# A change to a kernel

A Trainium2 kernel in Tile. Each change is traced through the code before it is run; then its result is given, and at the end why.

## The inputs

From the reference program:

~~~python
D_MODEL = 2048
BATCH = 1
SEQ = 1024
DEPTH = 1
PLE_DIM = 256
D_MIX = D_MODEL
D_GLA = D_MIX // 2
D_SB = D_MIX - D_GLA
GLA_HEADS = 4
GLA_DK = (D_GLA // 2) // GLA_HEADS
GLA_DV = D_GLA // GLA_HEADS
GLA_GATE_RANK = 16
GLA_TAU = 16.0
GLA_CHUNK = 64
SB_HEADS = 8
SB_DH = D_SB // SB_HEADS
SB_BLOCK = 128
EPS = 1e-6
GLA_QK = GLA_HEADS * GLA_DK
SPLITS = [GLA_QK, GLA_QK, D_GLA, D_GLA, GLA_GATE_RANK, D_SB, D_SB, D_SB, D_SB]
D_IN = sum(SPLITS)
kernel_name = "hybrid_gla_stickbreaking_parallel_heads"
_drawn_inputs = setup_inputs
def setup_inputs(seed: int = 0) -> dict:
    key = jax.random.key(seed)
    ks = jax.random.split(key, 12)
    f32 = jnp.float32
    x = jax.random.normal(ks[0], (BATCH, SEQ, D_MODEL), f32)
    p = jax.random.normal(ks[1], (DEPTH, BATCH, SEQ, PLE_DIM), f32)
    g_pre = 1.0 + 0.02 * jax.random.normal(ks[2], (DEPTH, D_MODEL), f32)
    w_in = jax.random.normal(ks[3], (DEPTH, D_MODEL, D_IN), f32) * D_MODEL ** -0.5
    w_a2 = jax.random.normal(ks[4], (DEPTH, GLA_GATE_RANK, GLA_QK), f32) * GLA_GATE_RANK ** -0.5
    b_a = 0.1 * jax.random.normal(ks[5], (DEPTH, GLA_QK), f32)
    g_gla_head = 1.0 + 0.02 * jax.random.normal(ks[6], (DEPTH, GLA_DV), f32)
    w_out = jax.random.normal(ks[7], (DEPTH, D_MIX, D_MODEL), f32) * D_MIX ** -0.5
    g_post = 1.0 + 0.02 * jax.random.normal(ks[8], (DEPTH, D_MODEL), f32)
    w_ple_gate = jax.random.normal(ks[9], (DEPTH, D_MODEL, D_MODEL), f32) * D_MODEL ** -0.5
    b_ple_gate = 0.02 * jax.random.normal(ks[10], (DEPTH, D_MODEL), f32)
    w_ple_proj = jax.random.normal(ks[11], (DEPTH, PLE_DIM, D_MODEL), f32) * PLE_DIM ** -0.5
    return {"x": x, "p": p, "g_pre": g_pre, "w_in": w_in, "w_a2": w_a2, "b_a": b_a,
            "g_gla_head": g_gla_head, "w_out": w_out, "g_post": g_post,
            "w_ple_gate": w_ple_gate, "b_ple_gate": b_ple_gate, "w_ple_proj": w_ple_proj}
def setup_inputs(seed=0):
    import zlib
    import numpy as np
    out = dict(_drawn_inputs(seed))
    spreads = {}
    factors = {}
    for name, (base, spread) in spreads.items():
        noise = np.random.default_rng([zlib.crc32(name.encode()), seed]).standard_normal(out[name].shape)
        drawn = base * np.exp(spread * noise) if base else spread * noise
        out[name] = __import__('jax').numpy.asarray(drawn.astype(out[name].dtype))
    for name, factor in factors.items():
        out[name] = (out[name] * factor).astype(out[name].dtype)
    return out
~~~

## The kernel

This version passes the check below.

~~~python
from collections import deque
import functools
import heapq
import itertools
import numpy as np
import concourse.bass as bass
from concourse import mybir
from concourse._compat import with_exitstack
F32 = mybir.dt.float32
F32R = mybir.dt.float32r
U8 = mybir.dt.uint8
U16 = mybir.dt.uint16
AF = mybir.ActivationFunctionType
ALU = mybir.AluOpType
P = 128
D = 2048
T = 1024
HT = 512
KT = D // P
HALVES = (0, 1)
GLA_HEADS = 4
SB_HEADS = 8
DK = 128
TAU = 16.0
EPS = 1e-6
PLE = 256
LEVELS = (64, 32, 16, 8, 4, 2, 1)
OFF_GQ, OFF_GK, OFF_GV, OFF_GG, OFF_LR = 0, 512, 1024, 2048, 3072
OFF_SQ, OFF_SK, OFF_SV, OFF_SG = 3088, 4112, 5136, 6160
def unit_offsets():
    offs = []
    for h in range(GLA_HEADS):
        offs += [OFF_GK + P * h, OFF_GQ + P * h, OFF_GV + 2 * P * h, OFF_GV + 2 * P * h + P]
    for h in range(SB_HEADS):
        offs += [OFF_SK + P * h, OFF_SQ + P * h, OFF_SV + P * h]
    offs += [OFF_GG + P * n for n in range(8)]
    offs += [OFF_SG + P * n for n in range(8)]
    return offs
N_UNITS = len(unit_offsets())
GATE0 = 40
EARLY_GATES = 4
LATE_SOLO = 2
SOLO = 3
RATE_GLA = 1.0
W0, W1, W2 = 3, 6, 1
RATE_SB = 0.9
W3 = 10
V_MID, V_END, VW = ("X", "X"), ("E", "E"), 3
L1, L2, PERIOD = 8, 8, 5
D0, D1, D2 = 42, 10, 5
@with_exitstack
def layer(ctx, tc, xT, w_in, w_lr, w_a2, b_a, g_pre, g_head, w_out, g_post,
          w_g, b_g, w_p, pT, ident, masks, sel_in, out):
    nc = tc.nc
    V, A, G, PE = nc.vector, nc.scalar, nc.gpsimd, nc.tensor
    dma = nc.sync.dma_start
    dma2 = nc.sync.dma_start
    const = ctx.enter_context(tc.tile_pool(name="const", bufs=1))
    act = ctx.enter_context(tc.tile_pool(name="act", bufs=1))
    wpool = ctx.enter_context(tc.tile_pool(name="w", bufs=4))
    dram = ctx.enter_context(tc.tile_pool(name="dram", bufs=1, space=bass.MemoryType.DRAM))
    psum = ctx.enter_context(tc.tile_pool(name="psum", bufs=1, space=bass.MemoryType.PSUM))
    serial = [0]
    def nm(base):
        serial[0] += 1
        return f"{base}_{serial[0]}"
    def ps(tag):
        bufs = {"dn": 4, "z": 2, "t": 1, "o": 1}[tag]
        return psum.tile([P, HT], F32, tag=tag, name=nm(tag), bufs=bufs)
    def load_const(ap, dt=F32):
        t = const.tile(list(ap.shape), dt, name=nm("c"))
        dma(t, ap)
        return t
    def mm(o, lhsT, rhs, start, stop):
        PE.matmul(o, lhsT, rhs, start=start, stop=stop)
    def f(t):
        return t.bitcast(F32)
    A.preload_act_table_set("natural_log_exp_and_others")
    gpre_s = load_const(g_pre)
    ones_r = const.tile([P, P], F32R, name="ones_r")
    def split(hi, lo, src, eng=None):
        A.activation(hi, src, AF.Copy)
        (eng or V).tensor_tensor(lo, src, f(hi), op=ALU.subtract)
    def raw_tile():
        return wpool.tile([P, HT], F32, tag="raw", name=nm("raw"), bufs=2)
    new_raw = [raw_tile]
    turn_raw = [0]
    lo_eng = [V]
    def wload(src):
        n = src.shape[-1]
        with tc.high_priority(offset=700):
            raw = new_raw[turn_raw[0] % len(new_raw)]()
            turn_raw[0] += 1
            hi = wpool.tile([P, HT], F32R, tag="hi", name=nm("hi"))
            lo = wpool.tile([P, HT], F32R, tag="lo", name=nm("lo"))
            dma(raw[:, :n], src)
            split(hi[:, :n], lo[:, :n], raw[:, :n], lo_eng[turn_raw[0] % len(lo_eng)])
        return hi, lo
    def act_pair(hf, k):
        return (act.tile([P, HT], F32R, tag=f"h{hf}_{k}", name=nm("ah")),
                act.tile([P, HT], F32R, tag=f"l{hf}_{k}", name=nm("al")))
    def dense(wsrc, acts, halves, evac):
        out_ps = {hf: ps("dn") for hf in halves}
        for q in range(KT // 4):
            hi, lo = wload(wsrc[q])
            for kk in range(4):
                k = 4 * q + kk
                sl = slice(kk * P, (kk + 1) * P)
                for hf in halves:
                    ah, al = acts[hf][k]
                    mm(out_ps[hf], hi[:, sl], ah, k == 0, False)
                    mm(out_ps[hf], lo[:, sl], ah, False, False)
                    mm(out_ps[hf], hi[:, sl], al, False, k == KT - 1)
                if k < KT - 1:
                    step()
        for hf in halves:
            with tc.high_priority(offset=300):
                evac(hf, out_ps[hf])
        step()
    urgent, jobs = deque(), deque()
    rate = [0.0, 0.0]
    def advance(queue):
        while queue:
            if next(queue[0], None) is not None:
                return True
            queue.popleft()
        return False
    def step():
        advance(urgent)
        rate[0] += rate[1]
        while rate[0] >= 1.0:
            rate[0] -= 1.0
            advance(jobs)
    def column_sums(z, src, hi, lo):
        split(hi, lo, src)
        mm(z, ones_r, hi, True, False)
        mm(z, ones_r, lo, False, True)
    def rsqrt_mean(acc, n, dst, new):
        z = ps("z")
        column_sums(z, acc, new(F32R), new(F32R))
        a, y, t = new(), new(), new()
        V.tensor_scalar(a, z, 1.0 / n, EPS, op0=ALU.mult, op1=ALU.add)
        A.activation(y, a, AF.Ln)
        A.activation(y, y, AF.Exp, scale=-0.5)
        V.tensor_tensor(t, y, y, op=ALU.mult)
        V.tensor_tensor(t, t, a, op=ALU.mult)
        V.tensor_scalar(t, t, -0.5, 1.5, op0=ALU.mult, op1=ALU.add)
        V.tensor_tensor(dst, y, t, op=ALU.mult)
    def new_rstd(hf):
        return const.tile([P, HT], F32, tag=f"rstd{hf}", name=nm("rstd"))
    rstd = {}
    def U(n):
        return [w_in[n, q] for q in range(4)]
    x_act = {hf: [None] * KT for hf in HALVES}
    acc = {}
    lr_ps = {0: ps("t"), 1: ps("o")}
    first = [{hf: ps("dn") for hf in HALVES} for _ in range(2)]
    with tc.tile_pool(name="start", bufs=1) as sp:
        ones = sp.tile([P, P], F32, name="ones")
        V.memset(ones, 1.0)
        V.tensor_copy(ones_r, ones)
        warm = ps("z")
        for _ in range(14):
            mm(warm[:, :P], ones, ones, True, True)
        lr_raw = sp.tile([P, KT, 16], F32, name="lr_raw")
        lr_w = sp.tile([P, KT, 32], F32, name="lr_w")
        dma(lr_raw, w_lr)
        G.memset(lr_w, 0.0)
        V.tensor_tensor(lr_w[:, :, :16], lr_raw,
                        gpre_s.rearrange("p (k o) -> p k o", o=1).to_broadcast([P, KT, 16]), op=ALU.mult)
        raws = {hf: [] for hf in HALVES}
        for q in range(4):
            w = [wload(w_in[n, q]) for n in range(2)]
            for kk in range(4):
                k = 4 * q + kk
                sl = slice(kk * P, (kk + 1) * P)
                for hf in HALVES:
                    raw = sp.tile([P, HT], F32, tag="xraw", name=nm("xraw"), bufs=12)
                    dma(raw, xT[hf, k])
                    raws[hf].append(raw)
                    ah, al = act_pair(hf, k)
                    x_act[hf][k] = (ah, al)
                    A.activation(ah, raw, AF.Copy, scale=gpre_s[:, k:k + 1])
                    V.scalar_tensor_tensor(al, raw, gpre_s[:, k:k + 1], f(ah), op0=ALU.mult,
                                           op1=ALU.subtract)
                    if k == 0:
                        acc[hf] = sp.tile([P, HT], F32, name=f"acc{hf}")
                        A.activation(acc[hf], raw, AF.Square)
                    else:
                        sq = sp.tile([P, HT], F32, tag=f"sq{hf}", name=nm("sq"), bufs=2)
                        A.activation(sq, raw, AF.Square)
                        (V if hf == 0 else G).tensor_tensor(acc[hf], sq, acc[hf], op=ALU.add)
                    for n in range(2):
                        mm(first[n][hf], w[n][0][:, sl], ah, k == 0, False)
                        mm(first[n][hf], w[n][1][:, sl], ah, False, False)
                        mm(first[n][hf], w[n][0][:, sl], al, False, k == KT - 1)
                    if kk == 3:
                        for g in range(4):
                            PE.matmul(lr_ps[hf][32 * g:32 * g + 32], lr_w[:, 4 * q + g], raws[hf][4 * q + g],
                                      start=q == 0, stop=q == 3, tile_position=(0, 32 * g))
        idn, gpost_s, bg_s, ba_s, ghead_s = (load_const(a) for a in (ident, g_post, b_g, b_a, g_head))
        with tc.high_priority(offset=1000):
            for hf in HALVES:
                rstd[hf] = new_rstd(hf)
                rsqrt_mean(acc[hf], D, rstd[hf],
                           lambda dt=F32: sp.tile([P, HT], dt, tag="rs", name=nm("rs"), bufs=5))
    o_d = [[dram.tile([P, HT], F32, name=f"o_d{n}_{hf}") for hf in HALVES] for n in range(KT)]
    og_d = [[dram.tile([P, HT], F32, name=f"og_d{n}_{hf}") for hf in HALVES] for n in range(KT)]
    with tc.tile_pool(name="att", bufs=1, reuse_waits="tile") as ap:
        BUFS = {"u": 12, "E": 2, "X": 2, "s": 2, "q": 1, "v": 1, "b": 1, "st": 2, "o": 1, "eb": 4}
        GLA_BUFS = {"a2": 1, "a2h": 1, "a2c": 1, "lr": 1, "kt": 1, "o2": 1, "mask": 1}
        SB_BUFS = {"E2": 2, "s2": 2}
        own = [tc.tile_pool(name="gla", bufs=1, reuse_waits="tile")]
        own.append(own[0].__enter__())
        def to_sb():
            own[0].__exit__(None, None, None)
            own[0] = tc.tile_pool(name="sb", bufs=1, reuse_waits="tile")
            own[1] = own[0].__enter__()
        def at(tag, shape=(P, HT), dt=F32):
            pool, bufs = (ap, BUFS[tag]) if tag in BUFS else (own[1], {**GLA_BUFS, **SB_BUFS}[tag])
            return pool.tile(list(shape), dt, tag=tag, name=nm(tag), bufs=bufs)
        lrT = at("lr", dt=F32R)
        mask_s = at("mask", (P, P + 512), U8)
        sel = at("E")
        dma(sel[:, :P + 2], sel_in)
        sel_r = at("X", (P, P), F32R)
        V.tensor_copy(sel_r, sel[:, :P])
        pick = const.tile([P, 2], F32, name="pick")
        V.tensor_copy(pick, sel[:, P:P + 2])
        mask_f = at("E")
        dma(mask_f, masks)
        V.tensor_copy(mask_s[:, P:], mask_f)
        V.tensor_copy(mask_s[:, :P], idn)
        def evac_plain(dst, scale=None):
            def go(hf, p):
                dst[hf] = at("u")
                if scale is None:
                    V.tensor_tensor(dst[hf], p, rstd[hf], op=ALU.mult)
                else:
                    V.scalar_tensor_tensor(dst[hf], p, scale, rstd[hf], op0=ALU.mult, op1=ALU.mult)
            return go
        def evac_turned(dst, parts):
            def go(hf, p):
                vt = at("v")
                V.tensor_tensor(vt, p, rstd[hf], op=ALU.mult)
                if parts == 1:
                    dst[hf] = at("u")
                else:
                    dst[hf] = (at("u", dt=F32R), at("u", dt=F32R))
                urgent.append(turn(vt, dst[hf], parts))
            return go
        def turn_by_dma(src, n, mid, tag):
            pl = at(mid, (P, 2 * n), U16)
            A.activation(pl.rearrange("p (two n) -> p two n", two=2),
                         src.bitcast(U16)[:, :2 * n].rearrange("p (n two) -> p two n", two=2), AF.Copy)
            tt = at(tag, (P, 2 * n), U16)
            nc.sync.dma_start(tt.rearrange("p (c t) -> p c t", t=P), pl, transpose=True)
            return tt.rearrange("p (two c t) -> p two c t", two=2, t=P)
        def turn(vt, dst, parts):
            w = turn_by_dma(vt, HT, V_MID[parts - 1], V_END[parts - 1])
            for _ in range(VW):
                yield 1
            full = dst if parts == 1 else at("o")
            V.tensor_copy(full.bitcast(U16).rearrange("p (c t two) -> p two c t", c=4, two=2), w)
            if parts == 2:
                split(*dst, full)
            yield 1
        def ch(t, c):
            return t[:, c * P:(c + 1) * P]
        def gla(h, kp, qp, vp):
            while urgent:
                yield 1
            a2, a2h, a2c = at("a2", (P, P)), at("a2h", (P, P), F32R), at("a2c", (P, P), F32R)
            dma2(a2, w_a2[:, h * P:(h + 1) * P])
            split(a2h, a2, a2)
            V.tensor_scalar(a2, a2, pick[:, 1:2], None, op0=ALU.mult)
            V.scalar_tensor_tensor(a2c, f(a2h), pick[:, 0:1], a2, op0=ALU.mult, op1=ALU.add)
            S = None
            for hf in HALVES:
                rows = slice(64 * hf, 64 * hf + 64)
                k, q = kp[hf], qp[hf]
                lg = ps("z")
                mm(lg, a2c[rows], lrT[rows], True, True)
                bias = ba_s[:, h:h + 1]
                b = at("b")
                V.tensor_scalar(b, lg, bias, 0.0, op0=ALU.add, op1=ALU.min)
                e = at("E")
                A.activation(e, lg, AF.Abs, bias=bias)
                A.activation(e, e, AF.Exp, scale=-1.0)
                A.activation(e, e, AF.Ln, bias=1.0)
                V.tensor_tensor(b, b, e, op=ALU.subtract)
                for c in range(4):
                    V.tensor_tensor_scan(ch(b, c), ch(b, c), ch(b, c), initial=0.0,
                                         op0=ALU.add, op1=ALU.bypass)
                sc = at("s")
                G.memset(sc, 0.0)
                qe = at("q")
                A.activation(qe, b, AF.Exp, scale=1.0 / TAU)
                b3 = b.rearrange("p (c t) -> p c t", c=4)
                eb = at("eb", (P, 4))
                V.tensor_copy(eb, qe[:, P - 1::P])
                ke = at("E")
                V.tensor_tensor(ke.rearrange("p (c t) -> p c t", c=4),
                                b3[:, :, P - 1:P].to_broadcast([P, 4, P]), b3, op=ALU.subtract)
                A.activation(ke, ke, AF.Exp, scale=1.0 / TAU)
                V.tensor_tensor(ke, ke, k, op=ALU.mult)
                G.tensor_tensor(qe, qe, q, op=ALU.mult)
                for _ in range(W0):
                    yield 1
                def cut(t, hl):
                    r = t.rearrange("p (n two h) -> p n two h", two=2, h=hl)
                    return r[:, :, 0, :], r[:, :, 1, :]
                def factors(hl):
                    n = HT // (2 * hl)
                    b_lo, b_hi = cut(b, hl)
                    ref = b_lo[:, :, hl - 1:hl].to_broadcast([P, n, hl])
                    e = at("E")
                    e_lo, e_hi = cut(e, hl)
                    V.tensor_tensor(e_lo, ref, b_lo, op=ALU.subtract)
                    V.tensor_tensor(e_hi, b_hi, ref, op=ALU.subtract)
                    A.activation(e, e, AF.Exp, scale=1.0 / TAU)
                    x = at("X")
                    x_lo, x_hi = cut(x, hl)
                    V.tensor_tensor(x_lo, e_lo, cut(k, hl)[0], op=ALU.mult)
                    V.tensor_tensor(x_hi, e_hi, cut(q, hl)[1], op=ALU.mult)
                    return x
                def upper(t, hl):
                    r = t.rearrange("p (c n two h) -> p c n two h", c=4, two=2, h=hl)
                    return r[:, :, :, 1, :]
                def mask(i, hl):
                    n = 64 // hl
                    m = mask_s[:, P + i * 64:P + (i + 1) * 64].rearrange("p (o n h) -> p o n h", o=1, h=hl)
                    return m.to_broadcast([P, 4, n, hl])
                def level(li, x):
                    hl = LEVELS[li]
                    z = ps("z")
                    n = P - hl
                    for c in range(4):
                        mm(z[:n, c * 64:(c + 1) * 64].rearrange("p (n h) -> p n h", h=hl), ch(x, c)[:, :n],
                           cut(ch(x, c), hl)[1], True, True)
                    V.copy_predicated(upper(sc[:n], hl), mask(li, hl)[:n],
                                      z[:n, :256].rearrange("p (c n h) -> p c n h", c=4, h=hl))
                def sums(src):
                    n = src.shape[-1]
                    hi, lo = at("X", dt=F32R), at("E", dt=F32R)
                    split(hi[:, :n], lo[:, :n], src)
                    return hi[:, :n], lo[:, :n]
                def add_up(hi, lo):
                    n = hi.shape[-1]
                    z = ps("z")
                    mm(z[:, :n], ones_r, hi, True, False)
                    mm(z[:, :n], ones_r, lo, False, True)
                    return z
                def prep_diag():
                    e = at("E")
                    V.tensor_tensor(e, k, q, op=ALU.mult)
                    return sums(e)
                def put_diag(x):
                    c4 = "p (c t) -> p c t"
                    V.copy_predicated(sc.rearrange(c4, c=4),
                                      mask_s[:, :P].rearrange(c4, c=1).to_broadcast([P, 4, P]),
                                      add_up(*x).rearrange(c4, c=4))
                def prep_one():
                    e = at("E", (P, 256))
                    b_lo, b_hi = (v[:, :, 0] for v in cut(b, 1))
                    V.tensor_tensor(e, b_hi, b_lo, op=ALU.subtract)
                    A.activation(e, e, AF.Exp, scale=1.0 / TAU)
                    V.tensor_tensor(e, e, cut(k, 1)[0][:, :, 0], op=ALU.mult)
                    V.tensor_tensor(e, e, cut(q, 1)[1][:, :, 0], op=ALU.mult)
                    return sums(e)
                def put_one(x):
                    z = add_up(*x)[:, :256].rearrange("p (c n h) -> p c n h", c=4, h=1)
                    V.copy_predicated(upper(sc, 1), mask(6, 1), z)
                def prep_two():
                    x_lo, x_hi = cut(factors(2), 2)
                    e = at("E")
                    e3 = e.rearrange("p (s n h) -> p s n h", s=2, h=2)
                    V.tensor_tensor(e3[:, 0], x_lo, x_hi, op=ALU.mult)
                    V.tensor_tensor(e3[:, 1], x_lo[:, :, ::-1], x_hi, op=ALU.mult)
                    return sums(e)
                def put_two(x):
                    z = add_up(*x).rearrange("p (s c n h) -> p s c n h", s=2, c=4, h=2)
                    V.copy_predicated(upper(sc, 2), mask(5, 2), z[:, 0])
                    V.copy_predicated(upper(sc, 2), mask(7, 2), z[:, 1])
                terms = [(prep_diag, put_diag)]
                for li in range(5):
                    terms.append((functools.partial(factors, LEVELS[li]), functools.partial(level, li)))
                terms += [(prep_two, put_two), (prep_one, put_one)]
                xs = [terms[0][0]()]
                for _ in range(W1):
                    yield 1
                tp = ps("t")
                for c in range(4):
                    PE.transpose(ch(tp, c), ch(ke, c), idn)
                ket = at("kt")
                A.activation(ket, tp, AF.Copy)
                for i in range(len(terms)):
                    if i + 1 < len(terms):
                        xs.append(terms[i + 1][0]())
                    for _ in range(W2 if i < 4 else 1):
                        yield 1
                    terms[i][1](xs[i])
                    yield 1
                ot = (at("o"), at("o2"))
                for pr in range(2):
                    op = ps("o").rearrange("p (v t) -> p v t", v=2)
                    for c in (2 * pr, 2 * pr + 1):
                        for dv in range(2):
                            reg = ch(op[:, dv], c % 2)
                            mm(reg, ch(vp[dv][hf], c), ch(sc, c), True, S is None)
                            if S is not None:
                                mm(reg, ch(S, dv), ch(qe, c), False, True)
                        if not (hf == 1 and c == 3):
                            ds = ps("t")
                            for dv in range(2):
                                mm(ch(ds, dv), ch(ket, c), ch(vp[dv][hf], c), True, True)
                            S1 = at("st", (P, 256))
                            if S is None:
                                A.activation(S1, ds[:, :256], AF.Copy)
                            else:
                                V.scalar_tensor_tensor(S1, S, eb[:, c:c + 1], ds[:, :256],
                                                       op0=ALU.mult, op1=ALU.add)
                            S = S1
                        yield 1
                    for dv in range(2):
                        A.activation(ot[dv][:, pr * 256:(pr + 1) * 256], op[:, dv], AF.Copy)
                sq = at("E")
                A.activation(sq, ot[0], AF.Square)
                sq2 = at("E")
                A.activation(sq2, ot[1], AF.Square)
                V.tensor_tensor(sq, sq, sq2, op=ALU.add)
                yield 1
                yield 1
                r = at("q")
                tags = iter("XEXEX")
                rsqrt_mean(sq, 256, r, lambda dt=F32: at(next(tags), dt=dt))
                for dv in range(2):
                    V.scalar_tensor_tensor(ot[dv], ot[dv], ghead_s[:, dv:dv + 1], r,
                                           op0=ALU.mult, op1=ALU.mult)
                    dma2(o_d[2 * h + dv][hf], ot[dv])
        def sb():
            scale = float(P) ** -0.5
            tick = [0]
            later = []
            def pause(n):
                for _ in range(n):
                    tick[0] += 1
                    while later and later[0][0] <= tick[0]:
                        heapq.heappop(later)[2]()
                    yield 1
            def at_tick(t, fn):
                heapq.heappush(later, (tick[0] + t, len(order), fn))
                order.append(0)
            order = []
            items = [(hf, pr, c0) for hf in HALVES for pr in range(2)
                     for c0 in range(HT * hf, -1, -HT)]
            for h in range(SB_HEADS):
                while h not in sb_ready or (h == 0 and urgent):
                    yield from pause(1)
                kp, qp, vp = sb_ready.pop(h)
                if h == 0:
                    to_sb()
                kh, kl, qs, carry, accum = {}, {}, {}, {}, {}
                for hf, tag in ((0, "b"), (1, "q")):
                    kh[hf] = at(tag, dt=F32R)
                    kl[hf] = at("u", dt=F32R)
                    split(kh[hf], kl[hf], kp[hf])
                    yield from pause(1)
                def query(hf, qi):
                    if (hf, qi) not in qs and qi < 4:
                        t = at("st", (P, 256), F32R)
                        split(t[:, :P], t[:, P:], ch(qp[hf], qi))
                        qs[hf, qi] = t
                    return qs.get((hf, qi))
                def scores(hf, qi, c0):
                    S = (4 * hf + qi + 1) * P
                    n = min(S, c0 + HT) - c0
                    z = ps("z")
                    t, kf = query(hf, qi), c0 // HT
                    mm(z[:, :n], t[:, :P], kh[kf][:, :n], True, False)
                    mm(z[:, :n], t[:, :P], kl[kf][:, :n], False, False)
                    mm(z[:, :n], t[:, P:], kh[kf][:, :n], False, True)
                    query(hf, qi + 1)
                    kq = at("X", (P, HT + 1))
                    tag = "E2" if qi % 2 else "E"
                    sg = at(tag)
                    A.activation(kq[:, :n], z[:, :n], AF.Sigmoid, scale=-scale)
                    A.activation(sg[:, :n], z[:, :n], AF.Sigmoid, scale=scale)
                    if c0 == HT * hf:
                        G.memset(kq[:, n:n + 1], 1.0)
                        for t, fill in ((kq, 1.0), (sg, 0.0)):
                            G.affine_select(out=t[:, n - P:n], in_=t[:, n - P:n],
                                            pattern=[[-1, P]], compare_op=ALU.is_gt,
                                            fill=fill, base=0, channel_multiplier=1)
                    else:
                        V.tensor_copy(kq[:, n:n + 1], carry[qi])
                    rev = kq[:, 0:n][:, ::-1]
                    V.tensor_tensor_scan(rev, rev, rev, initial=kq[:, n:n + 1],
                                         op0=ALU.mult, op1=ALU.bypass)
                    if c0 > 0:
                        carry[qi] = at("eb", (P, 4))[:, 0:1]
                        V.tensor_copy(carry[qi], kq[:, 0:1])
                    V.tensor_tensor(sg[:, :n], sg[:, :n], kq[:, 1:n + 1], op=ALU.mult)
                    return turn_by_dma(sg, n, "X", tag), n
                def turned(out, g, parts):
                    wt = at("v")
                    to = wt.bitcast(U16).rearrange("p (i j t two) -> p two i j t", i=2, j=2, two=2)
                    n = 0
                    for j, (w, wn) in enumerate(parts):
                        m = min(2, wn // P - 2 * g)
                        if m > 0:
                            V.tensor_copy(to[:, :, :m, j], w[:, :, 2 * g:2 * g + m])
                            n = max(n, 256 * (m - 1) + P * (j + 1))
                    wh, wl = at("s", dt=F32R), at("s2", dt=F32R)
                    split(wh[:, :n], wl[:, :n], wt[:, :n])
                    out.extend((wh, wl, n))
                def values(h, vp, accum, item, g, last, w):
                    hf, pr, c0 = item
                    if hf not in accum:
                        accum[hf] = ps("ot"[hf])
                    op, (wh, wl, n) = accum[hf], w
                    for i in range(2):
                        m = min(256, n - 256 * i)
                        reg = op[:, pr * 256:pr * 256 + m]
                        c = 2 * g + i
                        vh, vl = (ch(x, c) for x in vp[c0 // HT])
                        wi = slice(256 * i, 256 * i + m)
                        begin = c0 == HT * hf and c == 0
                        mm(reg, vh, wh[:, wi], begin, False)
                        mm(reg, vl, wh[:, wi], False, False)
                        mm(reg, vh, wl[:, wi], False, last and i == 1)
                    if last and pr == 1:
                        ot = at("o")
                        o4 = ot.rearrange("p (a j t) -> p a j t", a=2, j=2)
                        a4 = op.rearrange("p (a j t) -> p a j t", a=2, j=2)
                        for j in range(2):
                            A.activation(o4[:, :, j], a4[:, :, 1 - j], AF.Copy)
                        dma2(o_d[8 + h][hf], ot)
                for item in items:
                    hf, pr, c0 = item
                    rows = [scores(hf, 2 * pr, c0)]
                    yield from pause(1)
                    rows.insert(0, scores(hf, 2 * pr + 1, c0))
                    groups = rows[0][1] // 256
                    for g in range(groups):
                        w = []
                        at_tick(L1 + 2 * g, functools.partial(turned, w, g, rows))
                        at_tick(L1 + L2 + 2 * g, functools.partial(
                            values, h, vp, accum, item, g, c0 == 0 and g == groups - 1, w))
                    yield from pause(PERIOD)
            while later:
                yield from pause(1)
        sb_ready = {}
        def low_rank(hf):
            rows, rest = slice(64 * hf, 64 * hf + 64), slice(64 * hf + 32, 64 * hf + 64)
            t, hi, lo = at("v"), at("s", dt=F32R), at("s", dt=F32R)
            V.tensor_tensor(t, lr_ps[hf], rstd[hf], op=ALU.mult)
            split(hi, lo, t)
            for _ in range(W3):
                yield 1
            z = ps("z")
            mm(z, sel_r, hi, True, False)
            mm(z, sel_r, lo, False, True)
            A.activation(lrT[rows], z[rows], AF.Copy)
            V.tensor_tensor(lrT[rest], z[rest], f(lrT[rest]), op=ALU.subtract)
        rate[1] = RATE_GLA
        heads = [[{}, {}, {}, {}] for _ in range(GLA_HEADS)] + [[{}, {}, {}] for _ in range(SB_HEADS)]
        flat = [(h, i) for h, g in enumerate(heads) for i in range(len(g))]
        for u, (h, i) in enumerate(flat):
            dst = heads[h][i]
            if i == 1 and h < GLA_HEADS:
                ev = evac_plain(dst, float(DK) ** -0.5)
            elif i >= 2:
                ev = evac_turned(dst, 1 if h < GLA_HEADS else 2)
            else:
                ev = evac_plain(dst)
            if u < 2:
                for hf in HALVES:
                    with tc.high_priority(offset=1500):
                        dst[hf] = at("u")
                        A.activation(dst[hf], first[u][hf], AF.Copy, scale=1.0 if u == 0 else float(DK) ** -0.5)
                for hf in HALVES:
                    with tc.high_priority(offset=600):
                        V.tensor_tensor(dst[hf], dst[hf], rstd[hf], op=ALU.mult)
                if u == 1:
                    urgent.extend(low_rank(hf) for hf in HALVES)
            else:
                dense(U(u), x_act, HALVES, ev)
            if i == len(heads[h]) - 1:
                if h < GLA_HEADS:
                    jobs.append(gla(h, heads[h][0], heads[h][1], heads[h][2:]))
                else:
                    sb_ready[h - GLA_HEADS] = heads[h]
                    if h == GLA_HEADS:
                        jobs.append(sb())
                    rate[1] = RATE_SB if h > GLA_HEADS else rate[1]
        def early_gate(n):
            def go(hf, p):
                gu, ol = at("u"), at("u")
                dma2(ol, o_d[n][hf])
                V.tensor_tensor(gu, p, rstd[hf], op=ALU.mult)
                V.tensor_tensor(ol, ol, gu, op=ALU.mult)
                A.activation(gu, gu, AF.Sigmoid)
                V.tensor_tensor(ol, ol, gu, op=ALU.mult)
                dma2(og_d[n][hf], ol)
            return go
        for n in range(EARLY_GATES):
            dense(U(GATE0 + n), x_act, HALVES, early_gate(n))
        while urgent or jobs:
            advance(urgent) or advance(jobs)
        own[0].__exit__(None, None, None)
    with tc.tile_pool(name="gates", bufs=1, reuse_waits="tile") as gp:
        oA = [None] * KT
        def evac_gate(n):
            def go(hf, p):
                gu = gp.tile([P, HT], F32, tag="gu", name=nm("gu"), bufs=2)
                gs = gp.tile([P, HT], F32, tag="gs", name=nm("gs"), bufs=2)
                ol = gp.tile([P, HT], F32, tag="ol", name=nm("ol"), bufs=2)
                dma2(ol, o_d[n][hf])
                V.tensor_tensor(gu, p, rstd[hf], op=ALU.mult)
                A.activation(gs, gu, AF.Sigmoid)
                V.tensor_tensor(ol, ol, gu, op=ALU.mult)
                if hf == 0:
                    o = gp.tile([P, HT], F32, name=f"oA{n}")
                    oA[n] = o
                else:
                    o = gp.tile([P, HT], F32, tag="oB", name=nm("oB"), bufs=2)
                V.tensor_tensor(o, gs, ol, op=ALU.mult)
                if hf == 1:
                    dma2(og_d[n][1], o)
            return go
        for n in range(EARLY_GATES, KT - LATE_SOLO):
            dense(U(GATE0 + n), x_act, HALVES, evac_gate(n))
        for n in range(EARLY_GATES):
            oA[n] = gp.tile([P, HT], F32, name=f"oA{n}")
            dma2(oA[n], og_d[n][0])
        for hf in HALVES:
            for n in range(KT - LATE_SOLO, KT):
                dense(U(GATE0 + n), x_act, (hf,), evac_gate(n))
        o_act = {hf: [None] * KT for hf in HALVES}
        for k in range(KT):
            o_act[0][k] = act_pair(0, k)
            split(*o_act[0][k], oA[k])
    with tc.tile_pool(name="mix", bufs=1, reuse_waits="tile") as mp:
        def mt(tag, bufs):
            return mp.tile([P, HT], F32, tag=tag, name=nm(tag), bufs=bufs)
        for k in range(KT):
            raw = mt("xr", 2)
            dma2(raw, og_d[k][1])
            o_act[1][k] = act_pair(1, k)
            split(*o_act[1][k], raw)
        h_act = {hf: [None] * KT for hf in HALVES}
        p_act = {hf: [] for hf in HALVES}
        def load_p(hf):
            for k in range(2):
                raw = mt("xr", 2)
                dma2(raw, pT[hf, k])
                hi = mp.tile([P, HT], F32R, tag="m", name=nm("ph"), bufs=KT)
                lo = mp.tile([P, HT], F32R, tag="m", name=nm("pl"), bufs=KT)
                split(hi, lo, raw)
                p_act[hf].append((hi, lo))
        def mixing(hf):
            m = [None] * KT
            state = []
            def evac(n):
                def go(hf, p):
                    m[n] = mt("m", KT)
                    A.activation(m[n], p, AF.Copy)
                    if not state:
                        state.append(mt("acc", 1))
                        A.activation(state[0], p, AF.Square)
                        return
                    sq = mt("sq", 2)
                    A.activation(sq, p, AF.Square)
                    V.tensor_tensor(state[0], sq, state[0], op=ALU.add)
                return go
            for n in range(KT):
                if (hf, n) == (0, 4):
                    new_raw[:] = [raw_tile, raw_tile, lambda: mt("raw2", 1)]
                dense([w_out[n, q] for q in range(4)], o_act, (hf,), evac(n))
            xr = []
            for k in range(KT):
                xr.append(act.tile([P, HT], F32, tag=f"l{hf}_{k}", name=nm("xr")))
                dma2(xr[k], xT[hf, k])
            r = new_rstd(hf)
            tags = iter(("sq", "tt", "tt", "sq", "sq"))
            def new(dt=F32):
                return mp.tile([P, HT], dt, tag=next(tags), name=nm("rs"), bufs=2)
            with tc.high_priority(offset=600):
                rsqrt_mean(state[0], D, r, new)
            for k in range(KT):
                t = m[k]
                V.scalar_tensor_tensor(t, t, gpost_s[:, k:k + 1], r, op0=ALU.mult, op1=ALU.mult)
                V.tensor_tensor(t, t, xr[k], op=ALU.add)
                h_act[hf][k] = act_pair(hf, k)
                split(*h_act[hf][k], t, G)
                if hf == 1 and k in (5, 9):
                    load_p(k // 9)
        for hf in HALVES:
            mixing(hf)
        done = {}
        def gated(n, hf, delay):
            wr = mp.tile([P, 256], F32, tag="wpr", name=nm("wpr"), bufs=2)
            wh = mp.tile([P, 256], F32R, tag="wph", name=nm("wph"), bufs=2)
            wl = mp.tile([P, 256], F32R, tag="wpl", name=nm("wpl"), bufs=2)
            with tc.high_priority(offset=400):
                dma2(wr, w_p[n])
                split(wh, wl, wr)
            for _ in range(delay):
                yield 1
            pw = ps("z")
            for k in range(2):
                sl = slice(k * P, (k + 1) * P)
                ah, al = p_act[hf][k]
                mm(pw, wh[:, sl], ah, k == 0, False)
                mm(pw, wl[:, sl], ah, False, False)
                mm(pw, wh[:, sl], al, False, k == 1)
            while (n, hf) not in done:
                yield 1
            p = done.pop((n, hf))
            g = mt("sq", 2)
            A.activation(g, p, AF.Sigmoid, bias=bg_s[:, n:n + 1])
            t = mt("tt", 2)
            V.tensor_tensor(t, pw, g, op=ALU.mult)
            hh, hl = h_act[hf][n]
            o = mt("xr", 2)
            V.tensor_tensor(o, f(hh), f(hl), op=ALU.add)
            V.tensor_tensor(o, o, t, op=ALU.add)
            dma2(out[hf, n], o)
            yield 1
        def last_unit(n, halves):
            for hf in halves:
                urgent.append(gated(n, hf, D0 if n == 0 and hf == 0 else D1 if len(halves) == 1 else D2))
            dense([w_g[n, q] for q in range(4)], h_act, halves,
                  lambda hf, p: done.__setitem__((n, hf), p))
        for n in range(KT):
            last_unit(n, (0,) if n < SOLO else HALVES)
        for n in range(SOLO):
            last_unit(n, (1,))
        while urgent:
            advance(urgent)
def units(w):
    n = w.shape[1] // P
    w = w.reshape(4, 4, P, n, P)
    return np.ascontiguousarray(w.transpose(3, 0, 2, 1, 4)).reshape(n, 4, P, 4 * P)
def columns(v):
    return np.ascontiguousarray(v.reshape(-1, P).T)
def kernel(x, p, g_pre, w_in, w_a2, b_a, g_gla_head, w_out, g_post, w_ple_gate, b_ple_gate,
           w_ple_proj):
    import concourse.bacc as bacc
    import concourse.tile as tile
    from concourse.bass_utils import run_bass_kernel_spmd
    def c(a):
        return np.ascontiguousarray(np.asarray(a))
    def tokens(a):
        k = a.shape[1] // P
        return c(a.T.reshape(k, P, 2, HT).transpose(2, 0, 1, 3))
    w = np.asarray(w_in)[0]
    wi = np.concatenate([w[:, o:o + P] for o in unit_offsets()], axis=1)
    a2 = np.asarray(w_a2)[0]
    a2 = np.concatenate([a2] * 8, axis=0)
    lvl = np.zeros((P, 8, 64), np.float32)
    j = np.arange(P)
    for li, hl in enumerate(LEVELS):
        m = ((j // (2 * hl))[:, None] == np.arange(64 // hl)[None, :]) & ((j % (2 * hl)) < hl)[:, None]
        lvl[:, li] = np.repeat(m, hl, axis=1)
    up = np.arange(64)
    lvl[:, 5] = j[:, None] == 4 * (up // 2) + up % 2
    lvl[:, 7] = j[:, None] == 4 * (up // 2) + 1 - up % 2
    eye = np.eye(P)
    ins = {
        "xT": tokens(np.asarray(x)[0]),
        "w_in": units(wi),
        "w_lr": c(w[:, OFF_LR:OFF_LR + 16].reshape(KT, P, 16).transpose(1, 0, 2)),
        "w_a2": c(a2),
        "b_a": columns(np.asarray(b_a)[0]),
        "g_pre": columns(np.asarray(g_pre)[0]),
        "g_head": columns(np.asarray(g_gla_head)[0]),
        "w_out": units(np.asarray(w_out)[0]),
        "g_post": columns(np.asarray(g_post)[0]),
        "w_g": units(np.asarray(w_ple_gate)[0]),
        "b_g": columns(np.asarray(b_ple_gate)[0]),
        "w_p": c(np.asarray(w_ple_proj)[0].reshape(2, P, KT, P).transpose(2, 1, 0, 3)).reshape(KT, P, 256),
        "pT": tokens(np.asarray(p)[0, 0]),
        "ident": eye.astype(np.float32),
        "masks": lvl.reshape(P, -1),
        "sel_in": np.concatenate([(j[:, None] % 16 == j % 16), j[:, None] % 32 < 16,
                                  j[:, None] % 32 >= 16], axis=1).astype(np.float32),
    }
    nc = bacc.Bacc("TRN2", target_bir_lowering=False, num_devices=1)
    args = {n: nc.dram_tensor(n, a.shape, mybir.dt.from_np(a.dtype), kind="ExternalInput").ap()
            for n, a in ins.items()}
    out = nc.dram_tensor("out", (2, KT, P, HT), F32, kind="ExternalOutput").ap()
    with tile.TileContext(nc) as tc:
        layer(tc, *args.values(), out)
    r = run_bass_kernel_spmd(nc, [ins], core_ids=[0])
    o = np.asarray(r.results[0]["out"])
    return np.ascontiguousarray(o.transpose(0, 3, 1, 2)).reshape(1, T, D)
~~~

## The check

Each version is built for the chip and then run in the instruction-level simulator with its race detector on. The run must end, and the outputs must be finite and agree with the reference within bounds. A version can fail by a data race, a semaphore race, a deadlock, NaN or inf, wrong values, a read of memory that it has not written, or a refusal by the build. The simulator fills memory that was never written with NaN and refuses most reads of bytes that still belong to an earlier tile. Tile gives a tile its slot at its first write; tiles of one tag take their slots in the order in which the code first writes them, while other ready work may be reordered; a deadlock over slots is found when the kernel is built. The race detector takes semaphore waits and drains, with what follows from them, as order. Queue order serves between TensorE's matmuls and transposes, except in the row-tile case below; on another engine it does not order a compute instruction's write after an earlier compute instruction's read, whatever the distance. It also counts as data races, when nothing orders them, two engines on one PSUM bank and 32-partition quadrant, reads included; two matmuls from different row tiles of one tiling mode into one bank and quadrant; and two Pool instructions in which different Q7 cores both read or both write the same 16 partitions, the cores being counted from each operand's start partition. A wait on an engine's compute instruction covers its earlier compute instructions. Most reads of SBUF or PSUM bytes last written under another tensor's name are refused, padding included.

## Change 1, to the kernel above

~~~diff
--- before.py
+++ after.py
@@ -164,16 +164,30 @@
             mm(warm[:, :P], ones, ones, True, True)
         lr_raw = sp.tile([P, KT, 16], F32, name="lr_raw")
         lr_w = sp.tile([P, KT, 32], F32, name="lr_w")
-        dma(lr_raw, w_lr)
         G.memset(lr_w, 0.0)
-        V.tensor_tensor(lr_w[:, :, :16], lr_raw,
+        def start_lr():
+            dma(lr_raw, w_lr)
+            V.tensor_tensor(lr_w[:, :, :16], lr_raw,
                         gpre_s.rearrange("p (k o) -> p k o", o=1).to_broadcast([P, KT, 16]), op=ALU.mult)
         raws = {hf: [] for hf in HALVES}
         for q in range(4):
-            w = [wload(w_in[n, q]) for n in range(2)]
+            w = [] if q == 0 else [wload(w_in[n, q]) for n in range(2)]
+            if q == 0:
+                for n in range(2):
+                    w.append((raw_tile(), wpool.tile([P, HT], F32R, tag="hi", name=nm("hi")),
+                              wpool.tile([P, HT], F32R, tag="lo", name=nm("lo"))))
+            def first_w(n, a, b):
+                raw, hi, lo = w[n]
+                dma(raw[:, a:b], w_in[n, 0][:, a:b])
+                split(hi[:, a:b], lo[:, a:b], raw[:, a:b])
             for kk in range(4):
                 k = 4 * q + kk
                 sl = slice(kk * P, (kk + 1) * P)
+                if k == 1:
+                    start_lr()
+                if k < 2:
+                    for n in range(2):
+                        first_w(n, k * P, P if k == 0 else HT)
                 for hf in HALVES:
                     raw = sp.tile([P, HT], F32, tag="xraw", name=nm("xraw"), bufs=12)
                     dma(raw, xT[hf, k])
@@ -191,9 +205,10 @@
                         A.activation(sq, raw, AF.Square)
                         (V if hf == 0 else G).tensor_tensor(acc[hf], sq, acc[hf], op=ALU.add)
                     for n in range(2):
-                        mm(first[n][hf], w[n][0][:, sl], ah, k == 0, False)
-                        mm(first[n][hf], w[n][1][:, sl], ah, False, False)
-                        mm(first[n][hf], w[n][0][:, sl], al, False, k == KT - 1)
+                        wh, wl = w[n][-2:]
+                        mm(first[n][hf], wh[:, sl], ah, k == 0, False)
+                        mm(first[n][hf], wl[:, sl], ah, False, False)
+                        mm(first[n][hf], wh[:, sl], al, False, k == KT - 1)
                     if kk == 3:
                         for g in range(4):
                             PE.matmul(lr_ps[hf][32 * g:32 * g + 32], lr_w[:, 4 * q + g], raws[hf][4 * q + g],
~~~

### Trace

1. The diff, hunk by hunk.
- Hunk 1a: `dma(lr_raw, w_lr)` and the multiply into `lr_w[:, :, :16]` move into `start_lr()`, called at k == 1. `G.memset(lr_w, 0.0)` stays in front. Touches `lr_raw` [128,16,16], `lr_w` [128,16,32], `gpre_s`.
- Hunk 1b: for q == 0, `wload` is replaced by six tile() calls: two of tag "raw" (bufs=2), two "hi", two "lo" (pool bufs=4). `w[n]` is a triple.
- Hunk 1c: `first_w(n, a, b)` loads and splits columns a:b of `w_in[n, 0]`, called at k = 0 and k = 1, outside `high_priority`.
- Hunk 2: the matmuls into `first[n][hf]` (four "dn" banks) take `wh, wl = w[n][-2:]`.

2. Columns covered. `first_w(n, k * P, P if k == 0 else HT)` gives (a, b) = (0, 128) at k = 0 and (128, 512) at k = 1. Together they cover 0:512 with no overlap. The matmuls read `sl`: k = 0 reads 0:128, written at k = 0 before the `hf` loop. k = 1 reads 128:256, k = 2 reads 256:384 and k = 3 reads 384:512, all written by the k = 1 call, which also precedes the `hf` loop. No column of `hi` or `lo` is read before it is written under its own tile's name. `split` reads `raw[:, a:b]` right after the DMA that fills the same columns.

3. Unpacking. `first_w` is redefined at each q but called only when `k < 2`, so only at q == 0, where `raw, hi, lo = w[n]` meets a triple. `w[n][-2:]` yields (hi, lo) from the triple and from the pair that `wload` returns for q = 1..3. At k = 15 (q = 3, kk = 3), `sl` is 384:512 and the stop flag is `k == KT - 1`, as before. The start flag is `k == 0` on the first of three matmuls into each of four separate banks, so no accumulation group is disturbed.

4. Operand legality. `w_in[n, 0]` is [128, 512] fp32. Slicing it as `[:, 0:128]` gives runs of 512 bytes per partition at a pitch of 2048 bytes, and `[:, 128:512]` gives runs of 1536 bytes. The destination `raw` is F32 in SBUF, so the Sync-queue DMA does not cast. The Trainium skill, page "DMA: Bandwidth & Descriptors", reserves casts for the GpSimd queue and requires the partition to come from dim 0; both conditions hold. The activation writes F32R `hi[:, a:b]` at byte offset 0 or 512, which is 4-byte aligned. The subtract has two SBUF inputs that both start at partition 0. The engine is `V` by default, which equals `lo_eng[0]`.

5. Could the "raw" slots deadlock? There are two slots. Writes in code order: raw A (n = 0, k = 0), raw B (n = 1, k = 0), A again, B again (k = 1), then C and D from `wload` at q = 1. A and B now stay live until the k = 1 splits, instead of being freed after one split. C needs A's slot. The `wload` of q = 1 runs under `high_priority(offset=700)`, so could its DMA be queued on Sync ahead of A's second DMA and block it? C gets its slot at its first write, and that needs A's release, which follows A's last reader, the k = 1 `tensor_tensor`. What that reader needs: the DMA into `raw[:, 128:512]` of A, which needs no new slot, and the activation into `hi[:, 128:512]`, whose tile was placed at k = 0. Nothing in this chain needs C, an "xraw" slot or a matmul. A is released whatever else stalls, and B likewise, so the chain has no cycle.

6. "hi" and "lo" slots. With four slots each, q = 0 takes two and q = 1 the other two. q = 2 needs the slots of q = 0, freed after the k = 3, hf = 1 matmuls. Those need the k = 1 splits (step 5) and `ah`, `al` for k = 0..3. First writes follow code order: n = 0 then n = 1 at k = 0, then q = 1's tiles. The bufs and the largest tile shape per tag equal the earlier ones, so space does not grow.

7. `lr_w`: writers and readers. The GpSimd memset covers all 32 columns. The VectorE multiply overwrites columns 0:16 later, now at k = 1, and this write-after-write on one tile is in program order, which Tile turns into a semaphore wait. The first reader is `PE.matmul(lr_ps[hf][32 * g:32 * g + 32], lr_w[:, 4 * q + g], ...)` under `if kk == 3`, at k = 3, hf = 0. `start_lr()` at k = 1 precedes it in the traced program, so the matmul depends on both writers. `if k == 1` fires once, since k = 4q + kk equals 1 only at q = 0. `lr_raw` is written whole by its DMA before its only reader.

8. "xraw" slots. Each raw x tile stays live until the low-rank matmuls of its q. q = 0 uses 8 of the 12 slots (4 values of k, 2 halves). q = 1 can take 4 more (k = 4, 5) and k = 6 needs a release from q = 0. That release needs `lr_w`, hence the `lr_raw` DMA and the multiply. Neither waits on an "xraw" slot: `lr_raw` and `lr_w` are single tiles in `sp`, and `gpre_s` was loaded earlier. The q = 0 low-rank matmuls can therefore always run, and the slots come free.

9. Neighbours on each engine. On Sync, the two DMAs into A write disjoint columns, so the second does not overwrite bytes that the first split reads. On ScalarE, the k = 1 copy writes `hi[:, 128:512]` while TensorE may still read `hi[:, 0:128]` for k = 0; the bytes are disjoint and in SBUF, so no bank rule applies. On VectorE, the subtract reads `f(hi)` after the ScalarE write, a cross-engine read-after-write that Tile records per tile. A coarser tracking would only add waits from the k = 1 writes back to k = 0 readers, which point backwards in program order.

10. What goes with the removed `wload` calls. The priority offset goes, which alters timing only. `turn_raw[0]` ends two lower. `len(lo_eng)` is 1, and `len(new_raw)` is 1 until `new_raw[:] = [raw_tile, raw_tile, lambda: mt("raw2", 1)]`. Calls before that line: formerly 8 + 38·4 + 4·4 + 10·4 + 4·4 + 4·4 = 248, now 246. 248 mod 3 = 2 began with "raw2"; 246 mod 3 = 0 begins raw, raw, raw2. The cycle stays two "raw" tiles to one "raw2" tile. Each is freed by its own split, so the shifted phase changes no value and adds no wait that points forward.

11. Weighing. No fault was found in coverage, legality, slots or order. The riskiest new access is the second fill of raw A and B while both "raw" slots are held and a high-priority `wload` waits behind them. It is closed by `first_w(n, k * P, P if k == 0 else HT)` at k = 1, which needs no new slot and precedes the q = 1 loads. The arithmetic is unchanged, and the version is expected to pass.

Verdict before the run: it passes the check (chance of passing: 90 in 100).

### Result

The version passed the check.

## Why change 1 passed

A near version read memory that it had not written, or went out of bounds:

~~~text
RuntimeError: Attempt to read data for sbuf tensor hi_13_107 (id: 15) accessed memory that's uninitialized
~~~

From that version to this one:

~~~diff
--- before.py
+++ after.py
@@ -186,7 +186,8 @@
                 if k == 1:
                     start_lr()
+                if k < 2:
+                    for n in range(2):
+                        first_w(n, k * P, P if k == 0 else HT)
                 for hf in HALVES:
-                    if q == 0 and kk < 2:
-                        first_w(hf, kk * P, P if kk == 0 else HT)
                     raw = sp.tile([P, HT], F32, tag="xraw", name=nm("xraw"), bufs=12)
                     dma(raw, xT[hf, k])
~~~

The most fragile place is the order between the partial fills of the q = 0 weight tiles and the matmuls that read them. Each `hf` trip runs `for n in range(2): wh, wl = w[n][-2:]`, so the first trip already reads both units. The rule comes from the code and the message: every column of `hi` and `lo` must be written earlier in the traced program than the matmul that reads it. The block `if k < 2: for n in range(2): first_w(n, k * P, P if k == 0 else HT)` stands before `for hf in HALVES`. It fills columns 0:128 of both units at k = 0 and 128:512 at k = 1.

The near version called `first_w(hf, ...)` inside the `hf` loop, using the half as the unit index. At k = 0, hf = 0 only `w[0]` was filled. Counting `nm` calls (c 1, t 2, o 3, dn 4 to 7, z 8, then raw, hi, lo 9 to 11 and raw 12) makes serial 13 the `hi` tile of `w[1]`, which matches `hi_13_107`. The message names no instruction. The reader is likely `mm(first[n][hf], wh[:, sl], ah, k == 0, False)` with n = 1, hf = 0, k = 0. On a chip that matmul would likely consume stale SBUF bytes (not run).

The trace in hindsight. Step 2 decided it: both fills precede the `hf` loop and cover 0:128 and 128:512. It did not spell out that the hf = 0 trip needs both units, and step 11 ranked the "raw" slots as riskiest, whereas the near run failed on fill order. The counts in step 10 (248, 246, remainders 2 and 0) and step 8 (8 of 12 slots) recompute. Step 5's "Nothing in this chain needs ... a matmul" rested on an unprinted guess that Tile tracks byte ranges; step 9 covered the coarser case. The pass settles the slot doubts of steps 5, 6 and 8: the build found no deadlock.

To carry over. When a whole-tile load and split is cut into column pieces and moved into the consuming loop, list for the first inner trip every tile and column range that the matmuls read. Confirm that each was written earlier in program order, for every unit index and not just the one matching the loop variable.
